# A change to a kernel

A Trainium2 kernel in raw Bass for eight cores. Each change is traced through the code before it is run; then its result is given, and at the end why.

## The inputs

From the reference program:

~~~python
D_MODEL = 1024
BATCH = 16
SEQ = 2048
DEPTH = 1
HEAD_DIM = 64
ATTN_HEADS = 8
ATTN_WIDTH = ATTN_HEADS * HEAD_DIM
ROPE_DIM = HEAD_DIM // 4
ROPE_THETA = 500000.0
DILATED_PATTERNS = ((128, 1), (512, 4), (2048, 16))
HG_HEADS = 4
HG_EXPAND = 128
HG_VDIM = 128
HG_KDIM = HG_HEADS * HG_EXPAND
HG_WIDTH = HG_HEADS * HG_VDIM
HG_CHUNK = 64
MIX_WIDTH = ATTN_WIDTH + HG_WIDTH
IN_SIZES = (ATTN_WIDTH, ATTN_WIDTH, ATTN_WIDTH, HG_KDIM, HG_KDIM, HG_WIDTH, HG_WIDTH)
IN_COLS = sum(IN_SIZES)
D_FF = 2816
EPS = 1e-6
NEG_INF = -1e30
def setup_inputs(seed: int = 0) -> dict:
    key = jax.random.key(seed)
    ks = jax.random.split(key, 20)
    f32 = jnp.float32
    def nrm(k, shape, fan_in):
        return jax.random.normal(k, shape, f32) * (fan_in ** -0.5)
    def gain(k, shape):
        return 1.0 + 0.02 * jax.random.normal(k, shape, f32)
    return {
        'x': jax.random.normal(ks[0], (BATCH, SEQ, D_MODEL), f32),
        'ffn1_norm': gain(ks[1], (DEPTH, D_MODEL)),
        'ffn1_w1': nrm(ks[2], (DEPTH, D_MODEL, D_FF), D_MODEL),
        'ffn1_w3': nrm(ks[3], (DEPTH, D_MODEL, D_FF), D_MODEL),
        'ffn1_w2': nrm(ks[4], (DEPTH, D_FF, D_MODEL), D_FF),
        'mix_norm': gain(ks[5], (DEPTH, D_MODEL)),
        'w_in': nrm(ks[6], (DEPTH, D_MODEL, IN_COLS), D_MODEL),
        'q_norm': gain(ks[7], (DEPTH, HEAD_DIM)),
        'k_norm': gain(ks[8], (DEPTH, HEAD_DIM)),
        'hg_lb_logits': 0.1 * jax.random.normal(ks[9], (DEPTH + 1, HG_KDIM), f32),
        'hg_out_norm': gain(ks[10], (DEPTH, HG_VDIM)),
        'w_out': nrm(ks[11], (DEPTH, MIX_WIDTH, D_MODEL), MIX_WIDTH),
        'ffn2_norm': gain(ks[12], (DEPTH, D_MODEL)),
        'ffn2_w1': nrm(ks[13], (DEPTH, D_MODEL, D_FF), D_MODEL),
        'ffn2_w3': nrm(ks[14], (DEPTH, D_MODEL, D_FF), D_MODEL),
        'ffn2_w2': nrm(ks[15], (DEPTH, D_FF, D_MODEL), D_FF),
    }
~~~

## The kernel

This version passes the check below. Parts that the changes do not touch are left out, as marked.

~~~python
import numpy as np
import ml_dtypes
from collections import deque
from contextlib import ExitStack
import concourse.bass as bass
import concourse.mybir as mybir
from concourse.bass_utils import run_bass_kernel_spmd
F32 = mybir.dt.float32
BF16 = mybir.dt.bfloat16
AF = mybir.ActivationFunctionType
ALU = mybir.AluOpType
AX = mybir.AxisListType
# ... lines 13 to 19 left out
FILL = {"qk": 2, "att": 1, "ig": 0, "hg": 5, "gap": 4}
# ... lines 21 to 26 left out
SEMS = (
# ... lines 28 to 34 left out
    "d_wqkv", "q_mm", "q_va", "q_sq", "q_dv", "q_e", "q_rs", "q_tp", "q_qe", "q_ke", "v_one", "s_v", "d_v1", "d_v2",
    "s_mm", "a_exp", "a_msk", "pv", "o_e", "o_o", "s_den", "d_r8", "o_rc", "s_r8", "d_rb", "o_n0", "o_nm", "s_mx_0", "s_mx_1",
    "d_wi", "d_wg", "ig_mm", "ig_a", "ig_d", "d_wf", "d_wq", "hf_mm", "hq_mm", "h_t", "m_h", "h_af", "h_bt", "h_z", "h_P", "h_S",
    "h_R", "h_kk", "h_kd", "h_qd", "hk_tp", "h_kc", "h_at", "h_am", "h_st", "h_ch", "h_sb", "h_po", "h_sq", "h_e", "h_rs",
    "h_on", "h_ot", "h_oe", "s_ot",
# ... lines 40 to 45 left out
        self.sem = sem
        self.seen = {}
    def wait_ge(self, name, v):
        if v > self.seen.get(name, 0):
            self.e.wait_ge(self.sem[name], v)
            self.seen[name] = v
# ... lines 52 to 80 left out
GROUPS = attention_groups()
NSTEP = len(GROUPS)
NPV = NSTEP - 4
LAST = [max(k for k in range(NSTEP) if GROUPS[k][0] == b) for b in range(4)]
class Plan:
# ... lines 86 to 104 left out
    def group(self, bank=None):
        if bank is None:
            bank = min((b for b in range(3) if self.free_at[b] is not None), key=lambda b: self.free_at[b])
# ... lines 108 to 116 left out
        for p in range(passes):
            for c in range(NFC):
                out.append((kind, c, kind == 0 and s == 0 and p == 0))
    return out
def sequence_2():
    out = []
    for kind, s in ((0, 0), (0, 1), (1, 0), (1, 1)):
        for c in range(4):
            for d in range(8):
                out.append((kind, s, c, d if c % 2 == 0 else 7 - d))
    return out
def loads_2():
    loads, use, last, there, seen = [], [], {}, [], set()
    for g, (kind, s, c, d) in enumerate(GROUP2):
        mine = []
        for half in range(2):
            b = (kind, d, half)
            hit = [n for n in there if loads[n][0] == b]
            if hit:
                n = hit[0]
                there.remove(n)
            else:
                n = len(loads)
                old = there.pop(0) if len(there) == R2 else None
                loads.append((b, kind == 0 and b not in seen, n if old is None else loads[old][2], old))
                seen.add(b)
            there.append(n)
            last[n] = g
            mine.append(n)
        use.append(mine)
    return loads, use, last
SEQ13 = sequence_13()
GROUP2 = sequence_2()
LOAD2, USE2, LAST2 = loads_2()
KIND2 = min(n for n in range(len(LOAD2)) if LOAD2[n][0][0] == 1)
class Walk:
    def __init__(self, C, eng):
        self.C = C
        self.e = eng
        self.q = Queue(eng, C.sem)
        self.pl = Plan()
    def enter(self, conds):
        for name, v in conds:
            self.q.wait_ge(name, v)
    def setup(self): pass
    def tables(self): pass
    def wo_convert(self): pass
    def convert(self, n): pass
    def w13_load(self, n): pass
    def w13_keep(self, n): pass
    def w2_load(self, m): pass
    def w2_keep(self, m): pass
    def h1(self, u, j, bank, need, n, th): pass
    def h3(self, u, b1, j, bank, need, n, c, th): pass
    def xr_load(self, g): pass
    def w2(self, g, bank, need, th, part): pass
    def w2_out(self, g, j, bank): pass
    def x_load(self, it): pass
    def rs_load(self, it): pass
    def square(self, job, k, src, ready, quick, free): pass
    def xo_done(self): pass
    def sums(self, job, j, bank, free): pass
    def spread(self, job): pass
    def rs_store(self, job): pass
    def scale(self, it): pass
    def wqkv_load(self, s, a): pass
    def v_ones(self, s): pass
    def qkv(self, s, a, dt): pass
    def qk_dve(self, s, a, dt): pass
    def qk_turn(self, s, a, dt, free): pass
    def v_store(self, s, a): pass
    def v_load(self, s, a): pass
# ... lines 189 to 194 stand in the diff
    def chunk_mul(self, s, a, b): pass
    def ig_load(self, s, i): pass
    def ig(self, s, tt): pass
    def wf_load(self, s, h): pass
    def wq_load(self, s, h): pass
    def hg_init(self, s): pass
    def hg_f(self, s, b): pass
    def hg_gates(self, s, b): pass
    def hg_q(self, s, b): pass
    def hg_keys(self, s, b): pass
    def hg_kt(self, s, b): pass
    def hg_att(self, s, b): pass
    def hg_state(self, s, b): pass
    def hg_chain(self, s, b): pass
    def hg_po(self, s, b): pass
# ... lines 210 to 215 stand in the diff
    def wo(self, s, c, d): pass
    def finish(self): pass
def new_job(E, acc):
    E.pl.jobs += 1
    E.pl.acc_of[E.pl.jobs - 1] = acc
    return E.pl.jobs - 1
def squares(E, job, k, src, ready):
    pl = E.pl
    acc = pl.acc_of[job]
    free = None
    if k == 0:
        old = pl.last_on.get(acc)
        if old is not None:
            for f in list(pl.fins):
                if f[1] == old:
                    finish(E, f)
            free = pl.fin_mm[old]
        pl.last_on[acc] = job
    quick = ready is None and src["first"] is not None
    E.square(job, k, src, ready, quick, free)
    pl.sq += 1
    if k > 0 and quick:
        pl.ad0 += 1
    elif k > 0:
        pl.ad += 1
    pl.acc[job] = ("n_a0", pl.ad0) if quick else ("n_ad", pl.ad)
def finish(E, f):
    pl = E.pl
    pl.fins.remove(f)
    finish_sum(E, f[1])
    if f[2] is not None:
        push_scale(E, *f[2])
def finish_sum(E, job):
    pl = E.pl
    k = pl.complete()
    pl.fin_at[job] = pl.fin
    if pl.own_bank:
        E.sums(job, k, 3, pl.b3)
        pl.ev += 1
        pl.b3 = [("f_ev", pl.ev)]
    else:
        bank, need = pl.group()
        E.sums(job, k, bank, [("f_ev", need)])
        pl.ev += 1
        pl.free_at[bank] = pl.ev
    pl.fin += 1
    pl.fin_mm[job] = k + 1
    if job >= 2:
        pl.stores.append([3, job])
def push_squares(E, c, job, first=None):
    for k in range(8):
        E.pl.items.append({"what": "sq", "x": "x", "c": c, "k": k, "job": job, "first": None if first is None else 8 * first + k})
    if first is not None:
        E.pl.items.append({"what": "fin", "job": job})
def push_scale(E, src, c, job, gain, kind, at, waits=(), first=None):
    pl = E.pl
    n = pl.bc
    pl.bc += 1
    for k in range(8):
        pl.items.append({"what": "sc", "x": src, "c": c, "k": k, "job": job, "gain": gain, "dst": (kind, at), "n": n, "waits": waits,
                         "first": None if first is None else 8 * first + k})
def tick(E, force=False):
    pl = E.pl
    pl.ticks += 1
    if pl.items:
        it = pl.items[0]
        ready = it["what"] == "fin" or it["first"] is not None or ("i" in it and (force or pl.ticks >= it["asked"] + RXT))
        if ready:
            pl.items.popleft()
            if it["what"] == "fin":
                finish_sum(E, it["job"])
                E.spread(it["job"])
            elif it["what"] == "sq":
                squares(E, it["job"], it["k"], it, None)
                if it["first"] is None:
# ... lines 291 to 294 left out
            else:
                E.scale(it)
                pl.sc += 1
                if it["first"] is None:
# ... lines 299 to 307 left out
    for it in pl.items:
        if it["what"] == "fin" or pl.held == RXT:
            break
        if it["first"] is None and "i" not in it:
# ... lines 312 to 320 left out
def sums_due(E, step=1):
# ... lines 322 to 342 left out
def w2_ahead(E, upto=len(LOAD2)):
    pl = E.pl
    while pl.l2 < min(upto, pl.w2_lim) and (LOAD2[pl.l2][3] is None or LOAD2[pl.l2][3] in pl.free2):
# ... lines 346 to 435 left out
                E.w2_out(g, done, bank)
                pl.ev += 1
                pl.free_at[bank] = pl.ev
                _, _, c, d = GROUP2[g]
                pl.xs[4 * s + c, d] = ("s_xr_%d" % (g % RX), 16 * (g // RX + 1))
                if kind == 0:
                    squares(E, job, k, E.C.xr[g % RX], ("f_ev", pl.ev))
                    pl.xr_sq[g] = pl.sq
                if g + 2 < g_end:
                    E.xr_load(g + 2)
                if k == 7 and kind == 0:
                    pl.fins.append([3, job, ("xs", c, job, 1, "hTm", c) if s == 0 and c >= 2 else None])
                    pl.sjob[4 * s + c] = job
                yield
def fill(E, n):
    pl = E.pl
    for _ in range(n):
        if pl.stream is None:
            return
        try:
            next(pl.stream)
        except StopIteration:
            pl.stream = None
            return
        pl.pieces += 1
        pl.left -= 1
        if pl.converting and pl.pieces % 3 == 0 and pl.nconv < NFC + 16:
            E.convert(pl.nconv)
            pl.nconv += 1
        sums_due(E)
        if pl.pieces % 2 == 0 or len(pl.items) > 2:
            tick(E)
def fill_all(E):
    while E.pl.stream is not None:
        fill(E, 1)
def chain_step(E):
    pl = E.pl
    for item in list(pl.chain):
        age, s, a, b = item
        if age == 2:
            E.chunk_r8(s, a, b)
        elif age == 4:
            E.chunk_rc(s, a, b)
        elif age == 5:
            E.chunk_rb(s, a, b)
        elif age == 7:
            E.chunk_mul(s, a, b)
            pl.chain.remove(item)
            continue
        item[0] += 1
def mixing(E, s):
    pl = E.pl
    for a in range(4):
        for dt in range(9):
            if dt < 8:
                while dt // 2 + 4 * s not in pl.hTm:
                    if (pl.fins or pl.stores) and pl.stream is not None:
                        fill(E, 1)
                    else:
                        sums_due(E)
                    tick(E, True)
                E.qkv(s, a, dt)
            fill(E, 1 if FILL["qk"] else 0)
            if dt < 8:
                E.qk_dve(s, a, dt)
            fill(E, FILL["qk"] - 1 if FILL["qk"] else 0)
            if dt >= 1:
                E.qk_turn(s, a, dt - 1, pl.b3)
                pl.b3 = [("q_ke", (s * 4 + a) * 8 + dt)]
            chain_step(E)
        E.v_store(s, a)
        if a < 3:
# ... lines 508 to 513 stand in the diff
            if k == 4:
# ... lines 515 to 527 stand in the diff
    fill(E, FILL["gap"])
    E.enter([("o_nm", 16 * (s + 1)), ("pv", 4 * NPV * (s + 1)), ("s_mx_0", 16 * 8 * (s + 1)), ("s_mx_1", 16 * 8 * (s + 1))])
    E.enter(pl.b3)
    pl.own_bank = False
    E.wf_load(s, 0)
    E.wq_load(s, 0)
    for tt in range(16):
        E.ig(s, tt)
        fill(E, FILL["ig"])
    E.enter([("ig_a", 32 * (s + 1)), ("ig_d", 16 * (s + 1))])
    E.hg_init(s)
    E.hg_f(s, 0)
    fill(E, 1)
    E.hg_gates(s, 0)
    E.hg_q(s, 0)
    fill(E, 1)
    E.hg_keys(s, 0)
    E.hg_kt(s, 0)
    fill(E, 1)
    n = FILL["hg"]
    pl.converting = s == 0
    for b in range(17):
        if b < 16:
            E.hg_att(s, b)
            E.hg_state(s, b)
        if b < 15:
            E.hg_f(s, b + 1)
            if b in (2, 6, 10):
                E.wf_load(s, b // 4 + 1)
        if b >= 1:
            E.hg_on(s, b - 1)
        if b == 15:
            E.wo_load(s, 1)
        fill(E, n - 5 if n else 0)
        if b < 16:
            E.hg_chain(s, b)
        if b == 15:
            E.mt_load(s, 1)
        fill(E, 1 if n else 0)
        if b >= 1:
            E.hg_ot(s, b - 1)
# ... lines 569 to 574 stand in the diff
                E.wq_load(s, b // 4 + 1)
        if b < 16:
            E.hg_po(s, b)
        if b < 15:
            E.hg_keys(s, b + 1)
        if b < 16:
            E.hg_sq(s, b)
        if b == 15:
            for i in range(4):
                E.xo_load(32 * s + i)
        fill(E, 2 if n else 0)
        if b < 15:
            E.hg_kt(s, b + 1)
        if b == 14:
            E.wo_load(s, 0)
            E.mt_load(s, 0)
        fill(E, 1 if n else 0)
    pl.converting = False
    while pl.left > 24:
        fill(E, 1)
    w13_ahead(E, pl.lag13 + R13)
    pl.own_bank, pl.b3 = True, [("h_oe", 16 * (s + 1))]
    for i in range(4, 6):
        E.xo_load(32 * s + i)
    if s == 0:
        push_scale(E, "xs", 4, pl.sjob[4], 1, "hTm", 4, [("hf_mm", 16), ("hq_mm", 16)])
    job = None
    for i in range(32):
        x, c, d = 32 * s + i, i // 8, i % 8
        if d == 0:
            job = new_job(E, 1 + c % 2)
        E.wo(s, c, d)
        pl.xs[4 * s + c, d] = ("s_xo_%d" % (x % RXO), 16 * (x // RXO + 1))
        squares(E, job, d, E.C.xo[x % RXO], ("wo_ev", x + 1))
        pl.xo_sq[x] = pl.sq
        if d == 7 and c + 2 < 4:
            E.mt_load(s, c + 2)
        if i + 6 < 32:
            E.xo_load(x + 6)
        if d == 7:
            pl.wjob[4 * s + c] = job
            pl.fins.append([4, job, ("xs", 4 * s + c, job, 2, "hT", c, [("f_mm", pl.mm)]) if c < (1 if s == 0 else 2) else None])
        if s == 0 and i == 24:
            push_scale(E, "xs", 5, pl.sjob[5], 1, "hTm", 5, [("wo_mm", 24)])
        if pl.stream is not None:
            fill(E, 1)
        else:
            sums_due(E)
        tick(E)
    fill_all(E)
    if s == 0:
        push_scale(E, "xs", 6, pl.sjob[6], 1, "hTm", 6, [("wo_mm", 32)])
        push_scale(E, "xs", 7, pl.sjob[7], 1, "hTm", 7,
                   [("wo_ev", 32), ("n_sq", pl.sq)] + [("s_xo_%d" % k, 64) for k in range(RXO)])
    else:
        E.xo_done()
def program(E):
    pl = E.pl
    pl.xjob, pl.sjob, pl.wjob, pl.xr_sq, pl.xo_sq = {}, {}, {}, {}, {}
    E.setup()
    w13_ahead(E, R13 - 1)
    for c in range(2):
        pl.xjob[c] = new_job(E, c)
        push_squares(E, c, pl.xjob[c], c)
        push_scale(E, "x", c, pl.xjob[c], 0, "hT", c, (), c)
    def next_first(kind, s, nh, nxt):
        def after(p):
            free = [("f_mm", pl.mm)]
            if (p + 1) * nh < 4:
                for i in range(nh):
                    c = 4 * s + (p + 1) * nh + i
                    push_scale(E, "x" if kind == 0 else "xs", c, pl.xjob[c] if kind == 0 else pl.wjob[c], 0 if kind == 0 else 2, "hT", i, free)
            elif nxt is not None:
# ... lines 648 to 658 left out
    fill(E, 7)
# ... lines 660 to 665 left out
class Tensor(Walk):
    def h1(self, u, j, bank, need, n, th):
        C, q, e = self.C, self.q, self.e
# ... lines 669 to 675 left out
        C, q, e = self.C, self.q, self.e
# ... lines 677 to 681 left out
        C, q, e = self.C, self.q, self.e
# ... lines 683 to 690 left out
        C, q, e = self.C, self.q, self.e
# ... lines 692 to 699 left out
        C, q, e = self.C, self.q, self.e
# ... lines 701 to 703 left out
    def qkv(self, s, a, dt):
        C, q, e = self.C, self.q, self.e
        N = (s * 4 + a) * 8 + dt
        q.wait_ge("d_wqkv", 16 * (s * 4 + a + 1))
        if dt < 2:
            q.wait_ge("a_exp", 2 * NSTEP * (s * 4 + a))
            q.wait_ge("o_e", 4 * (s * 4 + a))
            q.wait_ge("o_o", 4 * (s * 4 + a))
# ... lines 712 to 721 left out
        C, q, e = self.C, self.q, self.e
# ... lines 723 to 730 left out
    def scores(self, s, a, k):
        C, q, e = self.C, self.q, self.e
        P = s * 4 + a
# ... lines 734 to 745 left out
    def values(self, s, a, k):
        if k < 4:
            return
        C, q, e = self.C, self.q, self.e
        P = s * 4 + a
        b, tiles, pvs, m = GROUPS[k]
        V = P * NPV + k - 4
        q.wait_ge("o_e", 4 * P + b)
        q.wait_ge("o_o", 4 * P + b)
        q.wait_ge("d_v1" if pvs[0][0] == 1 else "q_va", 16 * (P + 1) if pvs[0][0] == 1 else 8 * (P + 1))
        q.wait_ge("a_msk", 2 * (NSTEP * P + k) + 2)
        for n, (ten, tile, c0, w, cols, first) in enumerate(pvs):
            for h in range(2):
                ins = e.matmul(C.ps[:, 6 + h, cols], lhsT=C.Vaug[ten][:, tile, 64 * h:64 * h + 128], rhs=C.pt[h][V % 3][:, c0:c0 + w],
                               start=first, stop=False, skip_group_check=True)
        if k in LAST:
            q.wait_ge("d_v2", 16 * (P + 1))
            for r in range(16):
                for h in range(2):
                    ins = e.matmul(C.ps[:, 6 + h, r:r + 497:16], lhsT=C.Vaug[2][:, r, 64 * h:64 * h + 128],
# ... lines 766 to 768 left out
        C, q, e = self.C, self.q, self.e
# ... lines 770 to 782 left out
    def hg_f(self, s, b):
        C, q, e = self.C, self.q, self.e
        B, h = 16 * s + b, b // 4
        q.wait_ge("d_wf", 16 * (4 * s + h + 1))
        q.wait_ge("h_kc", B)
        if b >= 3:
            q.wait_ge("h_oe", B - 2)
# ... lines 790 to 794 left out
        C, q, e = self.C, self.q, self.e
        B, h = 16 * s + b, b // 4
# ... lines 797 to 802 left out
    def hg_kt(self, s, b):
        C, q, e = self.C, self.q, self.e
        B = 16 * s + b
        q.wait_ge("h_kk", B + 1)
        if b >= 2:
            q.wait_ge("h_oe", B - 1)
# ... lines 809 to 812 left out
        C, q, e = self.C, self.q, self.e
        B = 16 * s + b
# ... lines 815 to 820 left out
        C, q, e = self.C, self.q, self.e
        B, h = 16 * s + b, b // 4
# ... lines 823 to 830 left out
        C, q, e = self.C, self.q, self.e
        B, h = 16 * s + b, b // 4
# ... lines 833 to 847 left out
    def hg_ot(self, s, b):
        C, q, e = self.C, self.q, self.e
        B = 16 * s + b
        q.wait_ge("h_on", 4 * (B + 1))
        q.wait_ge("h_t", min(B + 3, 16 * (s + 1)))
        q.wait_ge("h_kc", min(B + 2, 16 * (s + 1)))
        for i in range(4):
            ins = e.transpose(out=C.psb[3][:, i, :], in_=C.on[:, i, :], identity=C.ident)
        ins.then_inc(C.sem["h_ot"], 1)
    def wo(self, s, c, d):
        C, q, e = self.C, self.q, self.e
# ... lines 859 to 862 left out
        q.wait_ge("h_oe", 16 * (s + 1))
# ... lines 864 to 867 left out
        ins.then_inc(C.sem["wo_mm"], 1)
class Scalar(Walk):
    def tables(self):
        C, q, e = self.C, self.q, self.e
        q.wait_ge("c_v", 1)
        e.activation(out=C.lbt[:, 0:4], in_=C.lbt[:, 0:4], func=AF.Tanh, scale=0.5).then_inc(C.sem["c_a"], 1)
    def h1(self, u, j, bank, need, n, th):
        C, q, e = self.C, self.q, self.e
        q.wait_ge("f_ev", self.pl.tu.get(u - 2, 0))
        q.wait_ge("f_mm", j + 1)
        e.activation(out=C.ft[u % 2][:, :], in_=C.ps[:, bank, :], func=AF.Tanh, scale=0.5).then_inc(C.sem["f_tanh"], 1)
    def square(self, job, k, src, ready, quick, free):
        C, q, e, pl = self.C, self.q, self.e, self.pl
        if ready is None:
            q.wait_ge(*C.x_there(src))
            src = C.x_tile(src)
        else:
            q.wait_ge(*ready)
        if k == 0:
            dst = C.acc[pl.acc_of[job]]
            if free is not None:
                q.wait_ge("f_mm", free)
        elif quick:
            dst = C.sqb[pl.ad0 % 2]
            q.wait_ge("n_a0", pl.ad0 - 1)
        else:
            dst = C.sqb[pl.ad % 2]
            q.wait_ge("n_a0", pl.ad0)
            q.wait_ge("n_ad", pl.ad - 1)
        e.activation(out=dst[:, :], in_=src[:, :], func=AF.Square, scale=1.0 / 32.0).then_inc(C.sem["n_sq"], 1)
    def qkv(self, s, a, dt):
        C, q, e = self.C, self.q, self.e
        P = s * 4 + a
        N = P * 8 + dt
        q.wait_ge("v_one", s + 1)
        q.wait_ge("pv", NPV * P)
        q.wait_ge("d_v2", 16 * P)
        q.wait_ge("d_v1", 16 * P)
        q.wait_ge("q_mm", 2 * N + 2)
        b0 = 4 + 2 * (dt % 2)
        e.copy(out=C.Vaug[0].rearrange("p t (k d) -> p t k d", d=64)[:, 2 * dt:2 * dt + 2, 0:3:2, :],
               in_=C.ps[:, b0:b0 + 2, 256:384].rearrange("p t (k d) -> p t k d", d=64)).then_inc(C.sem["q_va"], 1)
        q.wait_ge("q_dv", 7 * (N - 1) + 1)
        e.activation(out=C.sq[:, :, :], in_=C.ps[:, b0:b0 + 2, 0:256], func=AF.Square, scale=0.125).then_inc(C.sem["q_sq"], 1)
    def qk_turn(self, s, a, dt, free):
        C, q, e = self.C, self.q, self.e
        P = s * 4 + a
        N = P * 8 + dt
        q.wait_ge("c_v", 6)
        q.wait_ge("s_mm", 2 * NSTEP * P)
        q.wait_ge("q_tp", N + 1)
        e.activation(out=C.qT[:, dt * 256:(dt + 1) * 256].rearrange("p (a b) -> p a b", b=128), in_=C.psb[3][:, 0:2, :], func=AF.Identity,
                     scale=C.gqk[:, 0:1]).then_inc(C.sem["q_qe"], 1)
        e.copy(out=C.kT[:, dt * 256:(dt + 1) * 256].rearrange("p (a b) -> p a b", b=128), in_=C.psb[3][:, 2:4, :]).then_inc(C.sem["q_ke"], 1)
    def scores(self, s, a, k):
        C, q, e = self.C, self.q, self.e
        P = s * 4 + a
        K = NSTEP * P + k
        w = sum(t[4] for t in GROUPS[k][1])
        for h in range(2):
            q.wait_ge("s_mm", 2 * K + 1 + h)
            if k < 4:
                q.wait_ge("pv", NPV * P)
                dst = C.P3[:, h, 4 * k:4 * k + 4, :].rearrange("p r t -> p (r t)")
            else:
                V = P * NPV + k - 4
                q.wait_ge("pv", V - 2)
                dst = C.pt[h][V % 3][:, 0:w]
            e.activation(out=dst, in_=C.ps[:, 4 + h, 0:w], func=AF.Exp, scale=0.125).then_inc(C.sem["a_exp"], 1)
    def chunk_out(self, s, a, b):
        C, q, e = self.C, self.q, self.e
        P = s * 4 + a
        X = 4 * P + b
# ... lines 941 to 946 stand in the diff
        q.wait_ge("ig_mm", m + 1)
        e.copy(out=C.vtm[:, tt, :], in_=C.ps[:, 3 + (2 * tt) % 5, :]).then_inc(C.sem["ig_a"], 1)
        q.wait_ge("ig_mm", m + 2)
        q.wait_ge("ig_d", 16 * s + tt - 1)
        e.activation(out=C.tg[tt % 2][:, :], in_=C.ps[:, 3 + (2 * tt + 1) % 5, :], func=AF.Tanh, scale=0.5).then_inc(C.sem["ig_a"], 1)
    def hg_f(self, s, b):
        C, q, e = self.C, self.q, self.e
        B = 16 * s + b
        q.wait_ge("hf_mm", B + 1)
        q.wait_ge("h_kk", B)
        e.activation(out=C.t[:, :], in_=C.ps[:, 3, :], func=AF.Tanh, scale=0.5).then_inc(C.sem["h_t"], 1)
    def hg_kt(self, s, b):
        C, q, e = self.C, self.q, self.e
        B = 16 * s + b
        q.wait_ge("hk_tp", B + 1)
        q.wait_ge("h_st", 8 * (B - 1))
        e.copy(out=C.kktm[b % 2][:, :, :], in_=C.psb[3][:, 0:4, :]).then_inc(C.sem["h_kc"], 1)
    def hg_chain(self, s, b):
        C, q, e = self.C, self.q, self.e
        B = 16 * s + b
        q.wait_ge("h_ch", 8 * (B + 1))
        q.wait_ge("h_po", B)
        e.copy(out=C.Sbf[b % 2][:, :, :], in_=C.Sf[:, 1:9, :]).then_inc(C.sem["h_sb"], 1)
    def hg_sq(self, s, b):
        C, q, e = self.C, self.q, self.e
        B = 16 * s + b
        q.wait_ge("h_po", B + 1)
        q.wait_ge("h_rs", B - 1)
        q.wait_ge("h_sq", 4 * B)
        for i in range(4):
            e.activation(out=C.junk[:, i * 128:(i + 1) * 128], in_=C.ps[:, 7, i * 128:(i + 1) * 128], func=AF.Square, scale=2.0 / 128.0 ** 0.5,
                         accum_out=C.ss4[b % 2][:, i:i + 1]).then_inc(C.sem["h_sq"], 1)
    def hg_ot(self, s, b):
        C, q, e = self.C, self.q, self.e
        B = 16 * s + b
        q.wait_ge("h_ot", B + 1)
# ... lines 983 to 988 stand in the diff
        q.wait_ge("d_cf", 16)
        q.wait_ge("d_cg", 16)
        e.tensor_tensor(out=C.lbt[:, 0:4], in0=C.cf[:, LBL:LBL + 4], in1=C.cf[:, LBL + 4:LBL + 8], op=ALU.subtract).then_inc(C.sem["c_v"], 1)
        g16 = C.cf[:, G16:G16 + 64].unsqueeze(1).to_broadcast([128, 16, 64])
        for at in (COS, SIN):
            tab = C.cf[:, at:at + 1024].rearrange("p (t g) -> p t g", g=64)
            e.tensor_tensor(out=tab, in0=tab, in1=g16, op=ALU.mult).then_inc(C.sem["c_v"], 1)
        e.tensor_tensor(out=C.gqk[:, 0:1], in0=C.cf[:, GQ:GQ + 1], in1=C.cf[:, GK:GK + 1], op=ALU.mult).then_inc(C.sem["c_v"], 1)
        q.wait_ge("c_a", 1)
        e.tensor_scalar(out=C.lbt[:, 4:8], in0=C.lbt[:, 0:4], scalar1=0.25, scalar2=0.75, op0=ALU.mult, op1=ALU.add).then_inc(C.sem["c_v"], 1)
        e.tensor_scalar(out=C.lbt[:, 8:12], in0=C.lbt[:, 0:4], scalar1=-0.25, scalar2=0.25, op0=ALU.mult, op1=ALU.add).then_inc(C.sem["c_v"], 1)
        e.tensor_scalar(out=C.lbt[:, 12:16], in0=C.lbt[:, 0:4], scalar1=0.25, scalar2=-0.25, op0=ALU.mult, op1=ALU.add).then_inc(C.sem["c_v"], 1)
    def h3(self, u, b1, j, bank, need, n, c, th):
        C, q, e, pl = self.C, self.q, self.e, self.pl
        q.wait_ge("f_tanh", u + 1)
        q.wait_ge("f_mm", j + 1)
        e.scalar_tensor_tensor(out=C.ft[u % 2][:, :], in0=C.ft[u % 2][:, :], scalar=1.0, in1=C.ps[:, bank, :], op0=ALU.add,
                               op1=ALU.mult).then_inc(C.sem["f_ev"], 1)
        q.wait_ge("f_ev", pl.ev + 1)
        e.tensor_tensor(out=C.gT[th][:, c, :], in0=C.ft[u % 2][:, :], in1=C.ps[:, b1, :], op=ALU.mult).then_inc(C.sem["f_ev"], 1)
    def w2_out(self, g, j, bank):
        C, q, e = self.C, self.q, self.e
        q.wait_ge("f_mm", j + 1)
        xr = C.xr[g % RX][:, :]
        if g < 16:
            q.wait_ge("s_xr_%d" % (g % RX), 16 * (g // RX))
            q.wait_ge("n_sq", self.pl.xr_sq.get(g - RX, 0))
            x = C.x0[8 * GROUP2[g][2] + GROUP2[g][3]][:, :]
        else:
            q.wait_ge(*C.loadxr[g])
            x = xr
        e.scalar_tensor_tensor(out=xr, in0=C.ps[:, bank, :], scalar=0.25, in1=x, op0=ALU.mult, op1=ALU.add).then_inc(C.sem["f_ev"], 1)
    def sums(self, job, j, bank, free):
        C, q, e = self.C, self.q, self.e
        q.wait_ge("f_mm", j + 1)
        n = self.pl.fin_at[job]
        if n >= 2:
            q.wait_ge("n_dg", 2)
            q.wait_ge("s_rs_%d" % (n % 2), 16 * (n // 2 - 1))
        e.tensor_scalar(out=C.rv[n % 2][:, :], in0=C.ps[:, bank, 0:4], scalar1=EPS, scalar2=None, op0=ALU.add).then_inc(C.sem["f_ev"], 1)
    def square(self, job, k, src, ready, quick, free):
        if not quick or k == 0:
            return
        C, q, e, pl = self.C, self.q, self.e, self.pl
        q.wait_ge("n_sq", pl.sq + 1)
        q.wait_ge("n_a0", pl.ad0)
        acc = C.acc[pl.acc_of[job]][:, :]
        e.tensor_tensor(out=acc, in0=acc, in1=C.sqb[pl.ad0 % 2][:, :], op=ALU.add).then_inc(C.sem["n_a0"], 1)
    def spread(self, job):
        C, q, e = self.C, self.q, self.e
        q.wait_ge("d_cb", 16)
        q.wait_ge("n_rs", job + 1)
        q.wait_ge("n_bc", job)
        e.tensor_tensor(out=C.rsb[0].rearrange("p (a b) -> p a b", b=128), in0=C.ident.unsqueeze(1).to_broadcast([128, 4, 128]),
                        in1=C.rv[job].unsqueeze(2).to_broadcast([128, 4, 128]), op=ALU.mult).then_inc(C.sem["n_dg"], 1)
    def xo_done(self):
        for k in range(RXO):
            self.q.wait_ge("s_xo_%d" % k, 128)
        self.q.wait_ge("n_sq", self.pl.sq)
    def scale(self, it):
        C, q, e = self.C, self.q, self.e
        kind, at = it["dst"]
        for name, v in it["waits"]:
            q.wait_ge(name, v)
        q.wait_ge("d_cf", 16)
        if it["first"] is None:
            q.wait_ge("d_rs_%d" % (it["n"] % 2), 16 * (it["n"] // 2))
            rs = C.rsb[it["n"] % 2][:, :]
        else:
            q.wait_ge("n_bc", it["job"] + 1)
            rs = C.ps[:, 4 + it["job"], :]
        q.wait_ge(*C.x_there(it))
# ... lines 1061 to 1065 left out
    def v_ones(self, s):
        C, q, e = self.C, self.q, self.e
        e.memset(C.Vaug[0][:, :, 64:128], 1.0).then_inc(C.sem["v_one"], 1)
    def qk_dve(self, s, a, dt):
        C, q, e = self.C, self.q, self.e
# ... lines 1071 to 1075 left out
        e.tensor_reduce(out=C.ss8[N % 2][:, :], in_=C.sq.rearrange("p t (g d) -> p (t g) d", d=64), axis=AX.X, op=ALU.add).then_inc(C.sem["q_dv"], 1)
# ... lines 1077 to 1090 left out
    def scores(self, s, a, k):
        C, q, e = self.C, self.q, self.e
        P = s * 4 + a
# ... lines 1094 to 1107 left out
    def chunk_out(self, s, a, b):
        C, q, e = self.C, self.q, self.e
        P = s * 4 + a
        X = 4 * P + b
        q.wait_ge("pv", NPV * P + LAST[b] - 3)
        q.wait_ge("o_nm", X - 1)
        e.tensor_copy(out=C.EO[X % 2][:, 1, :], in_=C.ps[:, 7, :]).then_inc(C.sem["o_o"], 1)
    def chunk_rc(self, s, a, b):
        C, q, e = self.C, self.q, self.e
        X = 4 * (4 * s + a) + b
        q.wait_ge("d_r8", 16 * (X + 1))
        e.reciprocal(out=C.r8[:, :, :], in_=C.r8[:, :, :]).then_inc(C.sem["o_rc"], 1)
    def ig(self, s, tt):
        C, q, e = self.C, self.q, self.e
# ... lines 1122 to 1125 left out
        C, q, e = self.C, self.q, self.e
# ... lines 1127 to 1132 left out
        C, q, e = self.C, self.q, self.e
        B, h = 16 * s + b, b // 4
# ... lines 1135 to 1148 left out
        C, q, e = self.C, self.q, self.e
        B, h = 16 * s + b, b // 4
# ... lines 1151 to 1166 left out
        C, q, e = self.C, self.q, self.e
        B = 16 * s + b
# ... lines 1169 to 1173 left out
        C, q, e = self.C, self.q, self.e
        B = 16 * s + b
# ... lines 1176 to 1186 left out
        C, q, e = self.C, self.q, self.e
        B, h = 16 * s + b, b // 4
# ... lines 1189 to 1194 left out
        C, q, e = self.C, self.q, self.e
# ... lines 1196 to 1200 left out
class Gpsimd(Walk):
    last = ("c_p", 3)
    def setup(self):
        C, q, e = self.C, self.q, self.e
# ... lines 1205 to 1212 left out
        C, q, e = self.C, self.q, self.e
# ... lines 1214 to 1220 left out
    def w2_load(self, m):
# ... lines 1222 to 1224 left out
        C, q, e = self.C, self.q, self.e
        if old is not None:
# ... lines 1227 to 1231 left out
        C, q, e, pl = self.C, self.q, self.e, self.pl
# ... lines 1233 to 1240 left out
        C, q, e = self.C, self.q, self.e
# ... lines 1242 to 1247 left out
    def wqkv_load(self, s, a):
        C, q, e = self.C, self.q, self.e
        P = 4 * s + a
# ... lines 1251 to 1255 left out
        C, q, e = self.C, self.q, self.e
# ... lines 1257 to 1264 left out
    def chunk_mul(self, s, a, b):
        C, q, e = self.C, self.q, self.e
        X = 4 * (4 * s + a) + b
        q.wait_ge("d_rb", 32 * (X + 1))
        q.wait_ge("s_mx_%d" % (X % 2), 16 * (X // 2))
        q.wait_ge(*self.last)
        e.tensor_tensor(out=C.nrm[X % 2][0:64, :], in0=C.EO[X % 2][0:64, 0, :], in1=C.Rb[0:64, :], op=ALU.mult).then_inc(C.sem["o_n0"], 1)
        q.wait_ge("o_n0", X + 1)
        e.tensor_tensor(out=C.nrm[X % 2][64:128, :], in0=C.EO[X % 2][64:128, 1, :], in1=C.Rb[64:128, :], op=ALU.mult).then_inc(C.sem["o_nm"], 1)
        self.last = ("o_nm", X + 1)
    def ig_load(self, s, i):
        C, q, e = self.C, self.q, self.e
# ... lines 1277 to 1283 left out
        C, q, e = self.C, self.q, self.e
# ... lines 1285 to 1287 left out
        C, q, e = self.C, self.q, self.e
# ... lines 1289 to 1291 left out
        C, q, e = self.C, self.q, self.e
        B = 16 * s + b
# ... lines 1294 to 1301 left out
        C, e = self.C, self.e
# ... lines 1303 to 1305 left out
        C, e = self.C, self.e
# ... lines 1307 to 1311 left out
class Sync(Walk):
    def setup(self):
        C, e = self.C, self.e
# ... lines 1315 to 1321 left out
        C, e = self.C, self.e
        e.dma_start(out=C.cf[:, COS:NCF], in_=C.cf_d[:, COS:NCF]).then_inc(C.sem["d_cg"], 16)
    def w13_load(self, n):
        kind, c, first = SEQ13[n]
        if first:
            return
        C, q, e = self.C, self.q, self.e
        if kind == 0:
            n0 = self.pl.st13[(kind, c)]
            q.wait_ge("s_w13_%d" % (n0 % R13), C.keep13[n0])
        else:
            q.wait_ge("c_b", 16 * (NFC + 16))
        q.wait_ge("f_mm", self.pl.free13[n - R13])
        if SEQ13[n - R13][2]:
            q.wait_ge("s_w13_%d" % (n % R13), C.keep13[n - R13])
        e.dma_start(out=C.w13[n % R13][:, :, :, :], in_=C.w13_b[kind][c]).then_inc(C.sem["d_w13_%d" % (n % R13)], 16)
    def w13_keep(self, n):
        C, q, e = self.C, self.q, self.e
        kind, c, first = SEQ13[n]
        q.wait_ge(*C.load13[n])
        e.dma_start(out=C.w13_b[kind][c], in_=C.w13[n % R13][:, :, :, :]).then_inc(C.sem["s_w13_%d" % (n % R13)], 16)
    def w2_load(self, m):
        (kind, d, half), first, slot, old = LOAD2[m]
        if first:
            return
        C, q, e = self.C, self.q, self.e
        if kind == 0:
            m0 = self.pl.st2[kind, d, half]
            q.wait_ge("s_w2_%d" % LOAD2[m0][2], C.keep2[m0])
        else:
            q.wait_ge("c_b", 16 * (NFC + 16))
        q.wait_ge(*self.pl.free2[old])
        if LOAD2[old][1]:
            q.wait_ge("s_w2_%d" % slot, C.keep2[old])
        e.dma_start(out=C.w2s[slot][:, :, :], in_=C.w2_b[kind][d, half]).then_inc(C.sem["d_w2_%d" % slot], 16)
    def w2_keep(self, m):
        C, q, e = self.C, self.q, self.e
        (kind, d, half), first, slot, old = LOAD2[m]
        q.wait_ge(*C.load2[m])
        e.dma_start(out=C.w2_b[kind][d, half], in_=C.w2s[slot][:, :, :]).then_inc(C.sem["s_w2_%d" % slot], 16)
    def xr_load(self, g):
        C, q, e, pl = self.C, self.q, self.e, self.pl
        kind, s, c, d = GROUP2[g]
        if g < 16:
            return
        q.wait_ge("s_xr_%d" % (g % RX), 16 * (g // RX))
        q.wait_ge("n_sq", pl.xr_sq.get(g - RX, 0))
        if kind == 1:
            q.wait_ge(*pl.xs[4 * s + c, d])
        v = C.x_v if kind == 0 else C.xs_v
        e.dma_start(out=C.xr[g % RX][:, :], in_=v[4 * s + c, d]).then_inc(C.sem["d_xr_%d" % (g % RX)], 16)
    def w2_out(self, g, j, bank):
        C, q, e = self.C, self.q, self.e
        kind, s, c, d = GROUP2[g]
        q.wait_ge("f_ev", self.pl.ev + 1)
        v = C.out_v if kind == 1 else C.xs_v
        e.dma_start(out=v[4 * s + c, d], in_=C.xr[g % RX][:, :]).then_inc(C.sem["s_xr_%d" % (g % RX)], 16)
    def x_load(self, it):
        C, q, e = self.C, self.q, self.e
        i = it["i"]
        if i >= RXT:
            q.wait_ge(*self.pl.x_free[i - RXT])
        if it["x"] == "xs":
            q.wait_ge(*self.pl.xs[it["c"], it["k"]])
        v = C.x_v if it["x"] == "x" else C.xs_v
        e.dma_start(out=C.xt[i % RXT][:, :], in_=v[it["c"], it["k"]]).then_inc(C.sem["d_xt_%d" % (i % RXT)], 16)
    def rs_store(self, job):
        C, q, e = self.C, self.q, self.e
        n = self.pl.fin_at[job]
        q.wait_ge("n_rs", n + 1)
        e.dma_start(out=C.rsd[job:job + 1, :].rearrange("o (p c) -> p (o c)", c=4), in_=C.rv[n % 2][:, :]).then_inc(C.sem["s_rs_%d" % (n % 2)], 16)
    def rs_load(self, it):
        C, q, e, pl = self.C, self.q, self.e, self.pl
        n, at = it["n"], pl.fin_at[it["job"]]
        q.wait_ge("s_rs_%d" % (at % 2), 16 * (at // 2))
# ... lines 1397 to 1409 stand in the diff
        q.wait_ge("s_v", 16 * (P + 1))
        q.wait_ge("pv", NPV * P)
# ... lines 1412 to 1424 stand in the diff
        q.wait_ge("s_den", 32 * (X + 1))
        q.wait_ge("s_r8", 16 * X)
        e.dma_start(out=C.r8[:, :, :], in_=C.den[X % 2].rearrange("h (p a) -> p h a", a=4)).then_inc(C.sem["d_r8"], 16)
    def chunk_rc(self, s, a, b):
        C, q, e = self.C, self.q, self.e
        X = 4 * (4 * s + a) + b
        q.wait_ge("o_rc", X + 1)
        e.dma_start(out=C.rden[X % 2].rearrange("h (p a) -> p h a", a=4), in_=C.r8[:, :, :]).then_inc(C.sem["s_r8"], 16)
    def chunk_rb(self, s, a, b):
        C, q, e = self.C, self.q, self.e
        X = 4 * (4 * s + a) + b
        q.wait_ge("s_r8", 16 * (X + 1))
        q.wait_ge("o_nm", X)
        for h in range(2):
            e.dma_start(out=C.Rb[64 * h:64 * h + 64, :], in_=C.rden[X % 2][h:h + 1, :].to_broadcast([64, 512])).then_inc(C.sem["d_rb"], 16)
    def chunk_mul(self, s, a, b):
        C, q, e = self.C, self.q, self.e
# ... lines 1442 to 1452 stand in the diff
        q.wait_ge("h_qd", 16 * (s + 1))
        q.wait_ge("hk_tp", 16 * (s + 1))
        q.wait_ge("h_st", 8 * (16 * s + 15))
        q.wait_ge("h_po", 16 * s + 15)
        e.dma_start(out=C.wo[dh][:, :, :], in_=C.wout_b[dh]).then_inc(C.sem["d_wo_%d" % dh], 16)
    def mt_load(self, s, c):
        C, q, e = self.C, self.q, self.e
        n = 4 * s + c
        q.wait_ge("hf_mm", 16 * (s + 1))
        q.wait_ge("hq_mm", 16 * (s + 1))
        q.wait_ge("s_mx_0", 128 * (s + 1))
        q.wait_ge("s_mx_1", 128 * (s + 1))
        q.wait_ge("s_ot", 16 * (16 * s + 13 + c))
        if c >= 2:
            q.wait_ge("wo_mm", 32 * s + 8 * (c - 1))
        e.dma_start(out=C.mt[n % 2][:, :, :], in_=C.mixed[s, c]).then_inc(
            C.sem["d_mt_%d" % (n % 2)], 16)
    def xo_load(self, x):
        C, q, e = self.C, self.q, self.e
        s, c, d = x // 32, x // 8, x % 8
        if x % RXO < 4:
            q.wait_ge("hf_mm", 16 * (s + 1))
            q.wait_ge("hq_mm", 16 * (s + 1))
        else:
            q.wait_ge("h_oe", 16 * (s + 1))
        q.wait_ge("s_xo_%d" % (x % RXO), 16 * (x // RXO))
        q.wait_ge("n_sq", self.pl.xo_sq.get(x - RXO, 0))
        q.wait_ge(*self.pl.xs[c, d])
        e.dma_start(out=C.xo[x % RXO][:, :], in_=C.xs_v[c, d]).then_inc(C.sem["d_xo_%d" % (x % RXO)], 16)
    def wo(self, s, c, d):
        C, q, e = self.C, self.q, self.e
        x = 32 * s + 8 * c + d
        q.wait_ge("wo_ev", x + 1)
        e.dma_start(out=C.xs_v[4 * s + c, d], in_=C.xo[x % RXO][:, :]).then_inc(C.sem["s_xo_%d" % (x % RXO)], 16)
    def finish(self):
        q = self.q
        G = self.pl.g
        for k in range(RX):
            q.wait_ge("s_xr_%d" % k, 16 * len(range(k, G, RX)))
def counts(names):
    count, out = {}, {}
    for n, name in enumerate(names):
        if name is not None:
            count[name] = count.get(name, 0) + 16
            out[n] = (name, count[name])
    return out
def build():
    nc = bass.Bass("TRN2", target_bir_lowering=False)
    def din(name, shape, dt=F32):
        return nc.dram_tensor(name, shape, dt, kind="ExternalInput").ap()
    def scratch(name, shape, dt):
        return nc.dram_tensor(name, shape, dt, kind="Internal").ap()
    C = Store()
    C.x_v = din("x", [8, 8, 128, 512])
    C.out_v = nc.dram_tensor("out", [8, 8, 128, 512], F32, kind="ExternalOutput").ap()
    C.w13_d = [din("w13_%d" % i, [NFC, 128, 2, 8, 128]) for i in range(2)]
    C.w2_d = [din("w2_%d" % i, [8, 2, 128, 11, 128]) for i in range(2)]
    C.wqkv_d = din("wqkv", [4, 128, 8, 384])
    C.wi_d = din("wi", [128, 8, 512])
    C.wg_d = din("wg", [128, 8, 512])
    C.wfq_d = din("wfq", [4, 2, 128, 8, 128])
    C.wout_d = din("wout", [128, 8, 1024])
    C.cf_d = din("cf", [128, NCF])
    C.cb_d = din("cb", [128, NCB], BF16)
    C.xs_v = scratch("xs", [8, 8, 128, 512], F32)
    C.rsd = scratch("rsd", [24, 512], F32)
    C.w13_b = [scratch("w13b_%d" % i, [NFC, 128, 2, 8, 128], BF16) for i in range(2)]
    C.w2_b = [scratch("w2b_%d" % i, [8, 2, 128, 11, 128], BF16) for i in range(2)]
    C.wout_b = scratch("woutb", [2, 128, 8, 512], BF16)
    C.vsc = scratch("vsc", [S, 192], BF16)
    C.mixed = scratch("mixed", [2, 4, 128, 8, 512], BF16)
    den, rden = scratch("den", [2, 2, 512], F32), scratch("rden", [2, 2, 512], F32)
    C.den, C.rden = [den[i] for i in range(2)], [rden[i] for i in range(2)]
    C.keep13 = {n: v for n, (_, v) in counts(["s%d" % (n % R13) if first else None for n, (_, _, first) in enumerate(SEQ13)]).items()}
    C.keep2 = {n: v for n, (_, v) in counts(["s%d" % slot if first else None for _, first, slot, _ in LOAD2]).items()}
    C.load13 = counts([("c_w13_%d" if first else "d_w13_%d") % (n % R13) for n, (_, _, first) in enumerate(SEQ13)])
    C.loadxr = counts([None if g < 16 else "d_xr_%d" % (g % RX) for g in range(len(GROUP2))])
    C.load2 = counts([("c_w2_%d" if first else "d_w2_%d") % slot for _, first, slot, _ in LOAD2])
    with ExitStack() as st:
        sb = lambda name, shape, dt: st.enter_context(nc.sbuf_tensor(name, shape, dt))
        C.cf = sb("cf_sb", [128, NCF], F32)
        C.cb = sb("cb_sb", [128, NCB], BF16)
        small = sb("small", [128, 34], F32)
        C.mh, C.rv, C.ones = small[:, 0:8], [small[:, 8 + 4 * i:12 + 4 * i] for i in range(2)], small[:, 16:17]
        C.gqk, C.lbt = small[:, 17:18], small[:, 18:34]
        C.acc = [sb("acc%d" % i, [128, 512], F32) for i in range(3)]
        C.sqb = [sb("sqb%d" % i, [128, 512], F32) for i in range(2)]
        C.rsb = [sb("rsb%d" % i, [128, 512], F32) for i in range(2)]
        C.w13 = [sb("w13s%d" % i, [128, 2, 8, 128], BF16) for i in range(R13)]
        C.w2s = [sb("w2s%d" % i, [128, 11, 128], BF16) for i in range(R2)]
        hT0 = sb("hT0", [128, 8, 512], BF16)
        gT0 = sb("gT0", [128, NFC, 512], BF16)
        C.xr = [sb("xr%d" % i, [128, 512], F32) for i in range(RX)]
        C.ft = [sb("ft%d" % i, [128, 512], F32) for i in range(2)]
        C.xt = [sb("xt%d" % i, [128, 512], F32) for i in range(RXT)]
        hTm = sb("hTm", [128, 4 * 8 * 512], BF16)
        C.hTm = hTm.rearrange("p (c k t) -> p c k t", k=8, t=512)
        stage = sb("stage", [128, STAGE // 2], BF16)
        C.ps = st.enter_context(nc.psum_tensor("ps", [128, 8, 512], F32))
        C.psb = [C.ps[:, i, :].bitcast(BF16).rearrange("p (k t) -> p k t", t=128) for i in range(8)]
        C.sem = {n: st.enter_context(nc.semaphore(n)) for n in SEMS}
# ... lines 1554 to 1567 left out
        C.hT, C.gT = [hT0, hT1], [gT0, gT1]
        C.x0 = [carve(7168 + i * 2048, [128, 512], F32)[0] for i in range(16)]
        C.x_tile = lambda it: C.xt[it["i"] % RXT] if it["first"] is None else C.x0[it["first"]]
        C.x_there = lambda it: (("d_xt_%d" % (it["i"] % RXT), 16 * (it["i"] // RXT + 1)) if it["first"] is None
                                else ("d_x1", 128) if it["first"] >= 8 else ("d_x0" if it["first"] < 4 else "d_x2", 64))
        C.wqkv, o = carve(0, [128, 8, 384], BF16)
        C.sq, o = carve(o, [128, 2, 256], F32)
        C.rA, o = carve(o, [128, 8, 16], F32)
        C.rB, o = carve(o, [128, 8, 16], F32)
        C.r16, o = carve(o, [128, 8, 16], F32)
        C.rA, C.rB, C.r16 = [v.rearrange("p (t g) d -> p t g d", g=4) for v in (C.rA, C.rB, C.r16)]
        C.qr = [None, None]
        C.ss8, C.rs8 = [None, None], [None, None]
# ... lines 1581 to 1586 left out
        C.Vaug = [None] * 3
        for i in range(3):
            C.Vaug[i], o = carve(o, [128, 16, 192], BF16)
        C.qT, o = carve(o, [128, 2048], BF16)
        C.kT, o = carve(o, [128, 2048], BF16)
        C.P3, o = carve(o, [128, 2, 16 * 128], BF16)
        C.P3 = C.P3.rearrange("p h (r t) -> p h r t", t=128)
        C.pt = [[None] * 3, [None] * 3]
# ... lines 1595 to 1597 left out
        C.EO = [None, None]
        for i in range(2):
            C.EO[i], o = carve(o, [128, 2, 512], F32)
        C.Rb, o = carve(o, [128, 512], F32)
        C.nrm = [None, None]
        for i in range(2):
            C.nrm[i], o = carve(o, [128, 512], BF16)
        C.r8, o = carve(o, [128, 2, 4], F32)
        C.wi, o = carve(0, [128, 8, 512], BF16)
        C.wg, o = carve(o, [128, 8, 512], BF16)
        C.t, o = carve(0, [128, 512], F32)
        C.A, o = carve(o, [128, 513], F32)
        C.Suf, o = carve(o, [128, 513], F32)
        C.en, o = carve(o, [128, 513], F32)
        C.bt, o = carve(o, [128, 512], F32)
        C.kk, o = carve(o, [128, 512], BF16)
        C.kktm, C.qd, C.Sbf, C.attm, C.ss4, C.rs4 = [[None, None] for _ in range(6)]
        C.kktm[0], o = carve(o, [128, 4, 128], BF16)
# ... lines 1616 to 1631 left out
        C.oT, o = carve(o, [128, 512], BF16)
# ... lines 1633 to 1730 left out
~~~

## The check

Each version is built for the chip and then run in the instruction-level simulator with its race detector on. The run must end, and the outputs must be finite and agree with the reference within bounds. A version can fail by a data race, a semaphore race, a deadlock, NaN or inf, wrong values, a read of memory that it has not written, or a refusal by the build. The simulator fills memory that was never written with NaN and refuses most reads of bytes that still belong to an earlier tile.

## Change 1, to the kernel above

~~~diff
--- before.py
+++ after.py
@@ -189,6 +189,7 @@
     def scores(self, s, a, k): pass
     def values(self, s, a, k): pass
     def chunk_out(self, s, a, b): pass
+    def den_store(self, s, a, b): pass
     def chunk_r8(self, s, a, b): pass
     def chunk_rc(self, s, a, b): pass
     def chunk_rb(self, s, a, b): pass
@@ -210,6 +211,7 @@
     def hg_sq(self, s, b): pass
     def hg_on(self, s, b): pass
     def hg_ot(self, s, b): pass
+    def ot_store(self, s, b): pass
     def wo_load(self, s, dh): pass
     def mt_load(self, s, c): pass
     def xo_load(self, x): pass
@@ -508,6 +510,7 @@
             E.wqkv_load(s, a + 1)
         if s == 1 and a == 0:
             E.enter([("n_sq", pl.sq)] + [("s_xo_%d" % k, 64) for k in range(RXO)])
+        late = None
         for k in range(NSTEP + 1):
             if k < NSTEP:
                 E.scores(s, a, k)
@@ -515,13 +518,19 @@
                 E.v_load(s, a)
             if a == 3 and k in (6, 12):
                 E.ig_load(s, k // 6 - 1)
-            fill(E, FILL["att"])
+            fill(E, 1)
+            if late is not None:
+                E.den_store(*late)
+                late = None
+            fill(E, FILL["att"] - 1)
             chain_step(E)
             if k >= 1:
                 E.values(s, a, k - 1)
                 if k - 1 in LAST:
                     E.chunk_out(s, a, LAST.index(k - 1))
+                    late = (s, a, LAST.index(k - 1))
                     pl.chain.append([1, s, a, LAST.index(k - 1)])
+        E.den_store(*late)
     while pl.chain:
         fill(E, 1)
         chain_step(E)
@@ -569,6 +578,8 @@
         if b < 15:
             E.hg_gates(s, b + 1)
         fill(E, 1 if n else 0)
+        if b >= 1:
+            E.ot_store(s, b - 1)
         if b < 15:
             E.hg_q(s, b + 1)
             if b in (2, 6, 10):
@@ -941,6 +952,14 @@
         q.wait_ge("pv", NPV * P + LAST[b] - 3)
         q.wait_ge("o_nm", X - 1)
         e.copy(out=C.EO[X % 2][:, 0, :], in_=C.ps[:, 6, :]).then_inc(C.sem["o_e"], 1)
+    def den_store(self, s, a, b):
+        C, q, e = self.C, self.q, self.e
+        X = 4 * (4 * s + a) + b
+        q.wait_ge("d_r8", 16 * X)
+        q.wait_ge("o_e", X + 1)
+        e.dma_start(out=C.den[X % 2][0:1, :], in_=C.EO[X % 2][64:65, 0, :]).then_inc(C.sem["s_den"], 16)
+        q.wait_ge("o_o", X + 1)
+        e.dma_start(out=C.den[X % 2][1:2, :], in_=C.EO[X % 2][0:1, 1, :]).then_inc(C.sem["s_den"], 16)
     def ig(self, s, tt):
         C, q, e = self.C, self.q, self.e
         m = 32 * s + 2 * tt
@@ -983,6 +1002,18 @@
         q.wait_ge("s_ot", 16 * B)
         e.activation(out=C.oT[:, :].rearrange("p (a b) -> p a b", b=128), in_=C.psb[3][:, 0:4, :], func=AF.Identity,
                      scale=C.gout[:, 0:1]).then_inc(C.sem["h_oe"], 1)
+    def ot_store(self, s, b):
+        C, q, e = self.C, self.q, self.e
+        B = 16 * s + b
+        q.wait_ge("h_oe", B + 1)
+        e.dma_start(out=C.mixed[s, b % 4][:, 4 + b // 4, :], in_=C.oT[:, :]).then_inc(C.sem["s_ot"], 16)
+    def v_store(self, s, a):
+        C, q, e = self.C, self.q, self.e
+        P = 4 * s + a
+        q.wait_ge("q_va", 8 * (P + 1))
+        q.wait_ge("d_v1", 16 * P)
+        q.wait_ge("d_v2", 16 * P)
+        e.dma_start(out=C.vsc.rearrange("(t p) c -> p t c", p=128), in_=C.Vaug[0][:, :, :]).then_inc(C.sem["s_v"], 16)
 class Vector(Walk):
     def tables(self):
         C, q, e = self.C, self.q, self.e
@@ -1397,13 +1428,6 @@
         q.wait_ge("n_bc", 2)
         q.wait_ge("n_sc", pl.b_free[n - 2])
         e.dma_start(out=C.rsb[n % 2][:, :], in_=C.rsd[it["job"]:it["job"] + 1, :].to_broadcast([128, 512])).then_inc(C.sem["d_rs_%d" % (n % 2)], 16)
-    def v_store(self, s, a):
-        C, q, e = self.C, self.q, self.e
-        P = 4 * s + a
-        q.wait_ge("q_va", 8 * (P + 1))
-        q.wait_ge("d_v1", 16 * P)
-        q.wait_ge("d_v2", 16 * P)
-        e.dma_start(out=C.vsc.rearrange("(t p) c -> p t c", p=128), in_=C.Vaug[0][:, :, :]).then_inc(C.sem["s_v"], 16)
     def v_load(self, s, a):
         C, q, e = self.C, self.q, self.e
         P = 4 * s + a
@@ -1412,13 +1436,6 @@
         e.dma_start(out=C.Vaug[1].rearrange("p (j r) c -> p j (r c)", r=4),
                     in_=C.vsc.rearrange("(j p r) c -> p j (r c)", p=128, r=4)).then_inc(C.sem["d_v1"], 16)
         e.dma_start(out=C.Vaug[2].rearrange("p r c -> p (r c)"), in_=C.vsc.rearrange("(p r) c -> p (r c)", r=16)).then_inc(C.sem["d_v2"], 16)
-    def chunk_out(self, s, a, b):
-        C, q, e = self.C, self.q, self.e
-        X = 4 * (4 * s + a) + b
-        q.wait_ge("o_e", X + 1)
-        e.dma_start(out=C.den[X % 2][0:1, :], in_=C.EO[X % 2][64:65, 0, :]).then_inc(C.sem["s_den"], 16)
-        q.wait_ge("o_o", X + 1)
-        e.dma_start(out=C.den[X % 2][1:2, :], in_=C.EO[X % 2][0:1, 1, :]).then_inc(C.sem["s_den"], 16)
     def chunk_r8(self, s, a, b):
         C, q, e = self.C, self.q, self.e
         X = 4 * (4 * s + a) + b
@@ -1442,11 +1459,6 @@
         X = 4 * (4 * s + a) + b
         q.wait_ge("o_nm", X + 1)
         e.dma_start(out=C.mixed[s, b][:, a, :], in_=C.nrm[X % 2][:, :]).then_inc(C.sem["s_mx_%d" % (X % 2)], 16)
-    def hg_ot(self, s, b):
-        C, q, e = self.C, self.q, self.e
-        B = 16 * s + b
-        q.wait_ge("h_oe", B + 1)
-        e.dma_start(out=C.mixed[s, b % 4][:, 4 + b // 4, :], in_=C.oT[:, :]).then_inc(C.sem["s_ot"], 16)
     def wo_load(self, s, dh):
         C, q, e = self.C, self.q, self.e
         q.wait_ge("c_wo", 32)
~~~

### Trace

1. The diff, hunk by hunk.
   - `Walk` gains the stubs `den_store` and `ot_store`.
   - `mixing` sets `late = None` before the k loop.
   - In that loop `fill(E, FILL["att"])` splits into `fill(E, 1)`, a pending `E.den_store(*late)`, then `fill(E, FILL["att"] - 1)`. After `chunk_out`, `late` is set; one `den_store` follows the loop.
   - `E.ot_store(s, b - 1)` is added in the hg loop after `hg_gates` and a fill.
   - `Scalar` gains `den_store` (EO to den, `s_den`, new wait `d_r8` 16X), `ot_store` (oT to mixed, `s_ot`) and `v_store` (Vaug[0] to vsc, `s_v`).
   - `Sync` loses `v_store`, `chunk_out` and `hg_ot`.

2. Is each den store issued exactly once? `LAST` holds four step numbers, and the largest step, NSTEP-1, is the last step of its own batch. At k = NSTEP, `chunk_out` runs for it and sets `late`, so the call after the loop has a tuple. For an earlier chunk, `late` is set at k = LAST[b]+1 and consumed at LAST[b]+2, before that trip can set it again. FILL["att"] is 1, so the fills are 1 and 0: the number of pieces is unchanged. Sixteen chunks per s, each stored once.

3. `s_den` counts. Sync waits `q.wait_ge("s_den", 32 * (X + 1))`. Could increments of chunk X+1 fill the count while a row of X is in flight? The Trainium skill on DMA warns that two transfers in flight on one semaphore can do that. `den_store` for X+1 waits `d_r8` 16(X+1), so the r8 load of X has landed, and that load was issued only after `s_den` 32(X+1). For X=0 the wait is 0; for X=1 it is 16 after `s_den` 32; for X=15 it is 240 after 480. Only the two rows of one chunk are ever out together, and the wait wants both.

4. DRAM reuse of `den[X % 2]`. Chunk X=2 overwrites den[0], read by r8 load 0. `d_r8` 32 covers loads 0 and 1. The `d_r8` count itself is serial: r8 load X waits `s_r8` 16X, whose store waited `o_rc` X, and the reciprocal waited `d_r8` 16X. That closes the buffer and the semaphore.

5. Could the new `d_r8` wait deadlock ScalarE? At den_store(X), r8(X-1) is needed. Its chain item enters at age 1 on trip k0, becomes 2 on k0+1, and fires on k0+2. den_store(X) stands at trip k1+1 with k1 at least k0+1.
   - With a gap of 2 or more, the r8 load comes earlier in the walk.
   - With a gap of 1, it stands in the `chain_step` right after den_store in the same trip, with `fill(E, 0)` between.

   Its waits are `s_den` 32X, from the earlier den_store(X-1), and `s_r8` 16(X-1), from rc of X-2, which needs VectorE and older loads only. No printed Sync wait ahead of it asks for a later ScalarE instruction. Across a: the last chunk's den_store follows the loop, while its r8 runs in the next a's dt trips or in `while pl.chain`. Across s, X=16 needs 256, and the chain was emptied first. No cycle is found.

6. EO hazards. `q.wait_ge("o_e", X + 1)` covers ScalarE's own copy before the DMA reads row 64, and `o_o` X+1 covers VectorE's before row 0 of the other half. Overwriting EO[X%2] waits `o_nm` X-1, i.e. mul X-2, which waited `d_rb`, behind `s_r8`, `d_r8` and `s_den` of X-2. The store's read is finished.

7. Waits removed with Sync's `chunk_out`: `o_e` and `o_o`. Did anything on Sync lean on them? rc writes rden[X%2], read by the rb loads of X-2. Formerly `o_e` X+1 implied `o_nm` X-1. Now r8(X) waits `s_den` 32(X+1), whose issuer had waited `o_e` X+1, so the same implication reaches Sync before rc(X). The chain survives, one link longer.

8. `v_store` on ScalarE. It follows `qk_turn` for dt=7, with `q_va` 8(P+1) waited. The ones in columns 64:128 come from VectorE's memset; ScalarE's qkv waited `v_one` s+1. For vsc, the loads of P-1 are covered by `d_v1` and `d_v2` 16P. v_load on Sync waits `s_v` 16(P+1). P=0: 16; P=7: 128, single store each time. Overwriting Vaug[0] in the next qkv waits `d_v1` 16P, whose DMA was behind `s_v`.

9. `ot_store`. Trips b=1..16 give b-1=0..15. `hg_ot` writes oT, `ot_store` waits `h_oe` B+1, and the next `hg_ot` waits `s_ot` 16B. At B=1 it waits 16, from store 0 issued earlier on the same queue, so no self-block. Stores are serial, so `s_ot` counts mean complete prefixes.

10. Readers of mixed. mt_load(s,0) at b=14 waits `s_ot` 16(16s+13): stores 0..12, with b=12 the last for c=0, issued at trip 13. mt_load(s,1) at b=15 wants store 13, issued at trip 14. c=2 and 3 run in the wo loop, after store 15. All issued before need.

11. Waits removed with Sync's `hg_ot`: `h_oe`. wo_load(s,0) at b=14 formerly stood behind `h_oe` 16s+14. It waits `hk_tp` 16(s+1), and Tensor's hg_kt for b=15 waits `h_oe` B-1 = 16s+14, so that order is still reached, for the following mt_load too. The xo loads of i<4 at b=15 stood behind `h_oe` 16s+15 and now behind 16s+14; their own waits are `hf_mm` and `hq_mm` 16(s+1), while i=4,5 wait `h_oe` 16(s+1) explicitly. The offsets of xo, wo and mt are in omitted lines, so the overlay cannot be settled; the explicit split points to buffers freed by those matmuls.

12. Legality. The Trainium skill on DMA places plain copies on SP or ACT (HWDGE). The moved transfers keep dtypes (F32 den, BF16 vsc and mixed), touch no PSUM and have at most 128 partitions. Descriptors: v_store 128×16 runs over 16 engines, far below 65,535.

13. Weighing. The riskiest new access is den_store's overwrite of `den[X % 2]` from a queue other than the reader's; `q.wait_ge("d_r8", 16 * X)` closes it and the `s_den` mixing at once. What remains is the overlay behind the removed `h_oe` wait, a possible data race not shown by any printed line. The forecast is that the version passes.

Verdict before the run: it passes the check (chance of passing: 87 in 100).

### Result

The version passed the check. It also gave the right result on a Trainium2 chip.

## Why change 1 passed

A near version failed with a semaphore race:

~~~text
SemaphoreRace: Activation (I-18071) increments semaphore 181:s_den from 32 to 48 and is not ordered after SP (I-29134)'s wait for it >= 32, which can be met by Activation (I-18041) (incremented it to 16), Activation (I-18043) (incremented it to 32) and also by Activation (I-18043) (incremented it to 32) and this update: on hardware the wait may pass after either.
~~~

From that version to this one:

~~~diff
--- before.py
+++ after.py
@@ -531,5 +531,5 @@
                     late = (s, a, LAST.index(k - 1))
                     pl.chain.append([1, s, a, LAST.index(k - 1)])
-    E.den_store(*late)
+        E.den_store(*late)
     while pl.chain:
         fill(E, 1)
@@ -956,4 +956,5 @@
         C, q, e = self.C, self.q, self.e
         X = 4 * (4 * s + a) + b
+        q.wait_ge("d_r8", 16 * X)
         q.wait_ge("o_e", X + 1)
         e.dma_start(out=C.den[X % 2][0:1, :], in_=C.EO[X % 2][64:65, 0, :]).then_inc(C.sem["s_den"], 16)
~~~

The weakest place is `s_den`. The change moves the denominator stores from Sync's queue to ScalarE's, while Sync still waits `q.wait_ge("s_den", 32 * (X + 1))`. Each chunk adds 16 twice. For chunk 0 the wait is for 32.

In the near version `den_store` has no `q.wait_ge("d_r8", 16 * X)`. The message shows the result: Activation I-18041 brings `s_den` to 16, I-18043 to 32 and I-18071 to 48, and the last is not ordered after SP I-29134's wait for 32. Each chunk adds 16 twice, so I-18071 is the first store of chunk 1. The other line that differs, `E.den_store(*late)`, mends a separate fault that the message does not report: outside the loop over `a`, the next `late = None` drops the last chunk's store for a = 0, 1 and 2.

In this version chunk 1's store waits for `d_r8` 16. Only the r8 load of chunk 0 can supply that, and Sync issues that load after its wait for `s_den` 32. So the count cannot pass 32 before that wait is over. The same holds at every X, and the line also keeps `den[X % 2]` from being overwritten before it has been read.

The rule comes from the message: an increment that a wait is not meant to count, but that could help to meet it, must be ordered after that wait or after the increments that the wait counts. The Trainium skill on DMA gives the hardware reason, that two transfers in flight on one semaphore can fill a count before the earlier one has landed. The near version was not run on a chip. This version gave the right result there.

The trace in hindsight. Step 3 decided it: it asked whether chunk X+1's increments could fill the count for chunk X and closed that with the `d_r8` wait, the line whose absence the near version's message exposes. Step 11 partly rests on left-out lines: it says the overlay of xo, wo and mt "cannot be settled", and it also takes the increment of `hk_tp` from a line left out. The pass shows that the simulator's detector found no race behind the removed `h_oe` wait. The deadlock doubt of step 5 is settled for the run as well. The chip's right result shows no harm in that run, though it does not prove the order.

To carry over. When DMAs that raise a counted semaphore move from the waiter's own queue to another engine's, check that each later increment is ordered after the earlier wait or after the increments that it counts, for example by a semaphore raised by the work issued after that wait.
